# A change to a kernel

A Trainium2 kernel in raw Bass. Each change is traced through the code before it is run; then its result is given, and at the end why.

## The inputs

From the reference program:

~~~python
D_MODEL = 2048
BATCH = 1
SEQ = 256
DEPTH = 2
MEM_LEN = 256
EPS = 1e-6
ROPE_THETA = 10000.0
POOL_WINDOWS = (2, 4, 8, 16)
POOL_GROUPS = len(POOL_WINDOWS)
POOL_GC = D_MODEL // POOL_GROUPS
N_HEADS = 16
HEAD_DIM = D_MODEL // N_HEADS
IDX_HEADS = 16
IDX_DIM = 64
TOPK_MAX = 256
Q_BLOCK = 128
X_HEADS = 4
X_HEAD_DIM = 128
FFN_HIDDEN = ((8 * D_MODEL + 3 * 256 - 1) // (3 * 256)) * 256
ATTN_SPLITS = (N_HEADS * HEAD_DIM, HEAD_DIM, HEAD_DIM, IDX_HEADS * IDX_DIM, IDX_DIM, IDX_HEADS)
ATTN_IN = sum(ATTN_SPLITS)
N_POOL_LAYERS = (DEPTH + 1) // 2
N_ATTN_LAYERS = DEPTH // 2
HEAD_DIM_2 = 64
HALF_DIM = HEAD_DIM_2 // 2
N_MIXERS = 4
N_HEADS_PER_MIXER = 8
MIX_WIDTH = N_MIXERS * N_HEADS_PER_MIXER * HEAD_DIM_2
IN_COLS = 4 * MIX_WIDTH + N_HEADS_PER_MIXER
N_QK_NORMED = 3
RMS_EPS = 1e-6
DILATED_SEGMENTS = ((128, 1), (512, 4), (2048, 16))
MOBA_BLOCK = 256
MOBA_TOPK = 3
MOBA_Q_CHUNK = 64
NEG = -1e30
SCALE = HEAD_DIM_2 ** -0.5
_drawn_inputs = setup_inputs
def setup_inputs(seed=0):
    out = dict(first_inputs(seed))
    for name, value in second_inputs(seed + 1).items():
        if name != "x":
            out[name + "_2"] = value
    return out
def setup_inputs(seed=0):
    import zlib
    import numpy as np
    out = dict(_drawn_inputs(seed))
    spreads = {}
    factors = {'norm_xattn': 7.207,
     'norm_memory': 5.672,
     'norm_gain_2': 4.979,
     'q_norm_gain_2': 8.0,
     'k_norm_gain_2': 8.0}
    for name, (base, spread) in spreads.items():
        noise = np.random.default_rng([zlib.crc32(name.encode()), seed]).standard_normal(out[name].shape)
        drawn = base * np.exp(spread * noise) if base else spread * noise
        out[name] = jnp.asarray(drawn.astype(out[name].dtype))
    for name, factor in factors.items():
        out[name] = (out[name] * factor).astype(out[name].dtype)
    return out
~~~

## The kernel

This version passes the check below. Parts that the changes do not touch are left out, as marked.

~~~python
import numpy as np
import concourse.bass as bass
from concourse import mybir
from concourse.alu_op_type import AluOpType as ALU
from contextlib import ExitStack
F32 = mybir.dt.float32
F32R = mybir.dt.float32r
I32 = mybir.dt.int32
ACT = mybir.ActivationFunctionType
AX = mybir.AxisListType
P = 128
SEQ = 256
# ... lines 13 to 21 left out
CB = 512
# ... lines 23 to 37 left out
def program(nc, a):
    ctx = ExitStack()
    with ctx:
# ... lines 41 to 45 left out
        top = [base]
        def at(name, shape, off, dt=F32):
            return nc.alloc_sbuf_tensor_at(name, [P] + list(shape), dt, offset=off)
        def new(name, shape, dt=F32):
            off = top[0]
            top[0] += (4 * int(np.prod(shape)) + 31) // 32 * 32
            assert top[0] <= base + slab_bytes, (name, top[0] - base - slab_bytes)
            return at(name, shape, off, dt)
        x = new("x", [TB, D])
        actT_hi = new("actT_hi", [KT, SEQ], F32R)
        actT_lo = new("actT_lo", [KT, SEQ], F32R)
        w_raw = new("w_raw", [NS, UK * CB])
        w_hi = new("w_hi", [NS, UK * CB], F32R)
        w_lo = new("w_lo", [NS, UK * CB], F32R)
        SG = top[0]
        sg = new("sg", [TB, CB])
        hid = new("hid", [TB, CB])
        U = top[0]
        top[0] += 2 * HKT * SEQ * 4
        hidT_hi = at("hidT_hi", [HKT, SEQ], U, F32R)
        hidT_lo = at("hidT_lo", [HKT, SEQ], U + HKT * SEQ * 4, F32R)
        xn = at("xn", [TB, D], U)
        band = at("band", [4, 2, SEQ], U + 16384)
        pscale = at("pscale", [D], U + 65536)
        mem_s = at("mem_s", [TB, D], U + 49152)
        xkv = at("xkv", [TB, 1024], U + 45056)
        xkv1 = at("xkv1", [TB, 1024], U + 53248)
        xq = at("xq", [TB, 512], U + 24576)
        fgain = at("fgain", [D], U + 45056)
        ain = at("ain", [TB, ATTN_IN], U)
        def proj(r, m):
            return pall[:, 4 * r + m]
        kT = at("kT", [SEQ], U + 28672)
        kiT = at("kiT", [SEQ], U + 29696)
        selmask = at("selmask", [TB, SEQ], U + 30720)
        pall = at("pall", [16, TB, CB], U)
        yT_hi = at("yT_hi", [KT, SEQ], U + 16384, F32R)
        yT_lo = at("yT_lo", [KT, SEQ], U + 32768, F32R)
        SCR = U + 65536
        S2 = at("S2", [2, 4, SEQ], SCR)
        S3 = at("S3", [4, SEQ], SG + 4096)
        def S(n):
            return S3[:] if n % 3 == 2 else S2[:, n % 3]
        PT = at("PT", [2, 4, 2, P], SCR + 8192)
        qkT = at("qkT", [2, 4, SEQ], SCR + 16384)
        tmpA = at("tmpA", [2048], SCR)
        tmpB = at("tmpB", [2048], SCR + 8192)
# ... lines 93 to 103 stand in the diff
        gcols = new("gcols", [len(GAINS), KT])
        hgain = new("hgain", [2, 2, 3, 64])
        fbias = new("fbias", [2, TB, 8])
        pos = new("pos", [TB], I32)
        posf = new("posf", [TB])
        TABLES = top[0]
        sinT = new("sinT", [TB, 96])
        cosT = new("cosT", [TB, 96])
        ss = new("ss", [96])
        nv = new("nv", [96])
        rr = new("rr", [96])
        rt = new("rt", [96])
        rmem = new("rmem", [TB])
        rx = new("rx", [TB])
        fing = new("fing", [KT])
        nmx = new("nmx", [3, 4])
        sums = new("sums", [4, 4])
        rsum = new("rsum", [2, 4])
        wf = at("wf", [KT * 8], TABLES)
        wf_both = at("wf_both", [KT, 16], TABLES + KT * 8 * 4, F32R)
        fx = new("fx", [TB, 8])
        fl = new("fl", [TB, 8])
        lf = at("lf", [TB, 104], SG + 4096)
        sel = new("sel", [8], F32R)
        wis = at("wis", [TB, 16], SG + 1024)
        mx8 = new("mx8", [8])
        ncum = at("ncum", [SEQ], SG, F32R)
        fT = at("fT", [SEQ], SG + 2048)
        ang = at("ang", [TB, 96], U + 61440)
        rnd = at("rnd", [TB, 96], U + 62464)
        turnA = at("turnA", [256], SG + 1024)
        turnB = at("turnB", [256], SG + 3072)
        ropeA = at("ropeA", [1024], U + 32768)
        ropeB = at("ropeB", [1024], U + 36864)
        kidup = at("kidup", [TB, P], SCR)
        ixr = at("ixr", [2, 4, SEQ], SCR + 2048)
        isc = at("isc", [TB, SEQ], SCR + 10240)
        isw = at("isw", [SEQ], SCR + 12288)
        zero = at("zero", [SEQ], SCR + 13312)
        ps = ctx.enter_context(nc.psum_tensor("ps", [P, 8, 512], F32))
# ... lines 144 to 203 left out
        st_sp = sem("st_sp")
# ... lines 205 to 211 left out
        def add(name, wview, kts, pairs, cols, per_pair=2, width=CB):
# ... lines 213 to 223 left out
        add("kv0", wv(a["xattn_w_kv"][0]), [full] * 2, 1, two)
        add("pool", a["pool_w"].rearrange("l g (k p) n -> p (l g k) n", p=P), [four] * 4, 1, lambda i: (0,) * 4, 4)
        def add_xattn_ffn(l):
            add(f"xq{l}", wv(a["xattn_w_q"][l]), [full], 1, lambda i: (0,), 1)
            if l == 0:
                add("kv1", wv(a["xattn_w_kv"][1]), [full] * 2, 1, two)
            add(f"xo{l}", wv(a["xattn_w_o"][l]), [four] * 2, 2, two)
            add(f"fin{l}", wv(a["ffn_w_in"][l]), [full] * 2, HID // CB, lambda i: (i * CB, HID + i * CB))
            add(f"fout{l}", wv(a["ffn_w_out"][l]), [list(range(HKT))] * 2, 2, two)
        add_xattn_ffn(0)
        add("akv", wv(a["attn_w_in"][0]), [full] * 2, 1, lambda i: (4 * CB, 5 * CB))
        add("akv_end", wv(a["attn_w_in"][0]), [full], 1, lambda i: (6 * CB,), 1, ATTN_IN - 6 * CB)
        add("aq0", wv(a["attn_w_in"][0]), [full] * 2, 1, lambda i: (0, CB))
        add("aq1", wv(a["attn_w_in"][0]), [full] * 2, 1, lambda i: (2 * CB, 3 * CB))
        add("aout", wv(a["attn_w_out"][0]), [full] * 2, 2, two)
        add_xattn_ffn(1)
        for l in range(2):
            add(f"qk{l}", wv(a["w_in_2"][l]), [full] * 2, 2, lambda i: (2 * i * CB, (2 * i + 4) * CB))
            add(f"rest{l}", wv(a["w_in_2"][l]), [full] * NREST, 1, lambda i: tuple(c * CB for c in REST), NREST)
            add(f"out{l}", wv(a["w_out_2"][l]), [full] * 2, 2, two)
# ... lines 244 to 306 left out
        def dve_split(dve, us, i=0, body=0, first=False):
# ... lines 308 to 311 left out
            nc.vector.tensor_tensor(w_lo[:, v % NS], w_raw[:, v % NS], w_hi[:, v % NS].bitcast(F32),
                                    ALU.subtract).then_inc(w_lo_done, 1)
# ... lines 314 to 333 left out
        def pe_linear(pe, name, hi, lo, ready, ready0, k_off=0, mid=None, turned=None, unroll=False, rows=0):
            li = L[name]
            def body(i):
                for b in range(li.per_pair):
# ... lines 338 to 341 left out
                    for j in range(li.units):
# ... lines 343 to 348 left out
                        for kk in range(UK):
                            c = kk * li.width
                            for tb in range(TB):
                                if rows and i == 0 and b == 0 and j == 0 and kk == 0:
                                    pe.wait_ge(row_free[tb], rows)
                                for part, lhs in enumerate((hi, lo)):
                                    nc.tensor.matmul(
                                        ps[:, 2 * half + tb, 0:li.width], lhs[:, ks[kk], tb * P:(tb + 1) * P],
                                        w_hi[:, s, c:c + li.width],
                                        start=(j == 0 and kk == 0 and part == 0), stop=False)
                        pe.wait_ge(w_lo_done, us + 1 + i * li.body)
                        for kk in range(UK):
                            c = kk * li.width
                            for tb in range(TB):
                                mm = nc.tensor.matmul(
                                    ps[:, 2 * half + tb, 0:li.width], hi[:, ks[kk], tb * P:(tb + 1) * P],
                                    w_lo[:, s, c:c + li.width],
                                    start=False, stop=(j == li.units - 1 and kk == UK - 1))
                        mm.then_inc(w_used, 1)
# ... lines 368 to 373 left out
        def pe_rows(pe, name, hi, lo, k_off=0, ready=None, ready0=None, mid=None):
            li = L[name]
            def low(tb, j, s):
                for kk in range(UK):
                    k = UK * j + kk
                    mm = nc.tensor.matmul(ps[:, tb], hi[:, k + k_off, tb * P:(tb + 1) * P],
                                          w_lo[:, s, kk * CB:(kk + 1) * CB], start=False, stop=(k == KT - 1))
                return mm
            for e in range(li.per_pair):
                for j in range(li.units):
# ... lines 384 to 391 left out
                    for tb in range(TB):
# ... lines 393 to 396 left out
                        for kk in range(UK):
                            k = UK * j + kk
                            for part, lhs in enumerate((hi, lo)):
                                nc.tensor.matmul(ps[:, tb], lhs[:, k + k_off, tb * P:(tb + 1) * P],
                                                 w_hi[:, s, kk * CB:(kk + 1) * CB],
                                                 start=(k == 0 and part == 0), stop=False)
                        if not whole:
                            mm = low(tb, j, s)
                            if tb == 0:
                                mm.then_inc(row0_used, 1)
                    if whole:
                        pe.wait_ge(w_lo_done, us + 1)
                        for tb in range(TB):
                            mm = low(tb, j, s)
                    mm.then_inc(w_used, 1)
# ... lines 412 to 448 left out
        def vmark(ins):
            dve_n[0] += 1
            ins.then_inc(dve_step, 1)
        def vlink(ins):
            dve_n[0] += 1
            ins.then_inc(dve_step, 1)
            nc.vector.wait_ge(dve_step, dve_n[0])
# ... lines 456 to 478 left out
        def rstd(w, out=None):
            out = rr[:, 0:w] if out is None else out
            vlink(nc.vector.reciprocal(rr[:, 0:w], rt[:, 0:w]))
            vlink(nc.vector.tensor_tensor(rt[:, 0:w], rr[:, 0:w], rr[:, 0:w], ALU.mult))
            vlink(nc.vector.tensor_tensor(rt[:, 0:w], rt[:, 0:w], nv[:, 0:w], ALU.mult))
            vlink(nc.vector.tensor_scalar(rt[:, 0:w], rt[:, 0:w], -0.5, 1.5, ALU.mult, ALU.add))
            vlink(nc.vector.tensor_tensor(out, rr[:, 0:w], rt[:, 0:w], ALU.mult))
# ... lines 486 to 488 left out
        def dve_norm_steps(dve, name):
            n = NORMS.index(name)
            def variance():
                dve.wait_ge(sq_done, TB * (n + 1))
                nc.vector.tensor_scalar(nv[:, 0:TB], ss[:, 0:TB], 1.0 / D, EPS, ALU.mult, ALU.add).then_inc(var_done, 1)
# ... lines 494 to 496 left out
            def scales():
# ... lines 498 to 508 left out
                if name == "in0":
                    rstd(TB)
                    vlink(nc.vector.tensor_tensor(rx[:], rx[:], rr[:, 0:TB], ALU.mult))
# ... lines 512 to 521 left out
        RSTD = {n_: k + 1 for k, n_ in enumerate(n_ for n_ in NORMS if n_ not in ("mix0", "final"))}
# ... lines 523 to 541 left out
        def pe_turn(pe, name, src, ready, count, pool=False, part=None):
# ... lines 543 to 546 left out
            for c in range(*(part or (chunks,))):
# ... lines 548 to 551 left out
                for kk in range(2):
                    k = 2 * c + kk
                    if pool:
# ... lines 555 to 562 left out
                        mm = nc.tensor.matmul(out[:, o:o + P], src[:, 0, k * P:(k + 1) * P], band[:, g, 0, 0:P],
                                              start=True, stop=True)
                    else:
                        for h in range(TB):
# ... lines 567 to 569 left out
                            mm = nc.tensor.transpose(ps[:, 4 + c % 4, o:o + P], tile, ident[:])
                mm.then_inc(t_done, 1)
        def act_turn(act, name, gain=None, hi=None, k_off=0, part=None):
            t0, chunks = TS[name]
            hi = actT_hi if hi is None else hi
            if gain:
                act.wait_ge(gcols_in, 16)
            for c in range(*(part or (chunks,))):
                act.wait_ge(t_done, t0 + c + 1)
                k = 2 * c + k_off
                if gain is None:
                    nc.scalar.activation(hi[:, k:k + 2], ps[:, 4 + c % 4].rearrange("p (k t) -> p k t", k=2),
# ... lines 582 to 584 left out
                for kk in range(2):
                    ins = nc.scalar.activation(hi[:, k + kk], ps[:, 4 + c % 4, kk * SEQ:(kk + 1) * SEQ], ACT.Copy,
                                               scale=gcols[:, g, 2 * c + kk:2 * c + kk + 1])
                ins.then_inc(t_hi_done, 1)
        def dve_turn(dve, name, gain=None, hi=None, lo=None, k_off=0, part=None):
            t0, chunks = TS[name]
            hi, lo = (actT_hi, actT_lo) if hi is None else (hi, lo)
            for c in range(*(part or (chunks,))):
                dve.wait_ge(t_hi_done, t0 + c + 1)
                k = 2 * c + k_off
                if gain is None:
                    nc.vector.tensor_tensor(lo[:, k:k + 2], ps[:, 4 + c % 4].rearrange("p (k t) -> p k t", k=2),
                                            hi[:, k:k + 2].bitcast(F32), ALU.subtract).then_inc(t_lo_done, 1)
                    continue
                g = GAINS.index(gain)
                for kk in range(2):
                    ins = nc.vector.scalar_tensor_tensor(
                        out=lo[:, k + kk], in0=ps[:, 4 + c % 4, kk * SEQ:(kk + 1) * SEQ],
                        scalar=gcols[:, g, 2 * c + kk:2 * c + kk + 1],
                        in1=hi[:, k + kk].bitcast(F32), op0=ALU.mult, op1=ALU.subtract)
# ... lines 605 to 607 left out
        def pe_turn_x(pe, name, turned, i, b):
# ... lines 609 to 617 left out
            for c in range(2):
                for kk in range(2):
                    for h in range(TB):
                        o = kk * SEQ + h * P
                        k = 2 * c + kk
                        mm = nc.tensor.transpose(ps[:, 4 + 2 * p + c, o:o + P], stg[p][:, h, k * P:(k + 1) * P], ident[:])
                mm.then_inc(t_done, 1)
# ... lines 625 to 643 left out
        def dve_turn_x(dve, name, turned, i, b):
            t0 = TS[turned][0]
            e = block_no(name, i, b)
            for c in range(2):
                dve.wait_ge(t_hi_done, t0 + 2 * e + c + 1)
                for kk in range(2):
                    k = 2 * c + kk
                    hi, lo = x_home(turned, 4 * e + k)
                    ins = nc.vector.scalar_tensor_tensor(
                        out=lo, in0=ps[:, 4 + 2 * (b % 2) + c, kk * SEQ:(kk + 1) * SEQ], scalar=gain_of(turned, e, k),
                        in1=hi.bitcast(F32),
                        op0=ALU.mult, op1=ALU.subtract)
# ... lines 656 to 677 left out
        def dve_add_out(dve, name, turned):
            li = L[name]
            pool = name == "pool"
            def evac(i, b, used):
# ... lines 682 to 689 left out
                if pool:
                    sc = pscale[:, c0:c0 + CB].rearrange("p (o n) -> p o n", o=1).broadcast_to([P, TB, CB])
                    vlink(nc.vector.tensor_tensor(stg[b % 2][:], acc(b % 2), sc, ALU.mult))
                    nc.vector.tensor_tensor(stg[b % 2][:], xb, stg[b % 2][:], ALU.add).then_inc(stg_done, 1)
                else:
                    nc.vector.tensor_tensor(stg[b % 2][:], xb, acc(b % 2), ALU.add).then_inc(stg_done, 1)
# ... lines 696 to 709 left out
        def dve_last(dve, name):
            li = L[name]
            def evac(i, b, used):
                dve.wait_ge(w_used, used)
                xb = x[:, :, bass.ds(li.cols(i)[b], CB)]
                nc.vector.tensor_tensor(xb, xb, acc(b % 2), ALU.add).then_inc(acc_free[b % 2], 1)
# ... lines 716 to 722 left out
        def pe_ffn(pe, l):
            li = L[f"fin{l}"]
            h0 = NH * l
            def transposes(i):
                pe.wait_ge(hid_done, h0 + i)
                for j in range(4):
                    for h in range(TB):
                        mm = nc.tensor.transpose(ps[:, 4 + j // 2, (j % 2) * SEQ + h * P:(j % 2) * SEQ + (h + 1) * P],
                                                 hid[:, h, j * P:(j + 1) * P], ident[:])
                mm.then_inc(ht_done, 1)
            def body(i, first):
                for b in range(2):
# ... lines 735 to 744 left out
                    for j in range(li.units):
# ... lines 746 to 750 left out
                        for kk in range(UK):
                            k = UK * j + kk
                            for tb in range(TB):
                                for part, lhs in enumerate((actT_hi, actT_lo)):
                                    nc.tensor.matmul(
                                        ps[:, 2 * b + tb], lhs[:, k, tb * P:(tb + 1) * P],
                                        w_hi[:, s, kk * CB:(kk + 1) * CB], start=(k == 0 and part == 0), stop=False)
                        pe.wait_ge(w_lo_done, us + 1 + i * li.body)
                        for kk in range(UK):
                            k = UK * j + kk
                            for tb in range(TB):
                                mm = nc.tensor.matmul(
                                    ps[:, 2 * b + tb], actT_hi[:, k, tb * P:(tb + 1) * P],
                                    w_lo[:, s, kk * CB:(kk + 1) * CB], start=False, stop=(k == KT - 1))
                        mm.then_inc(w_used, 1)
# ... lines 766 to 802 left out
        def dve_ffn(dve, l):
            li = L[f"fin{l}"]
            h0 = NH * l
            def lo_part(i):
                dve.wait_ge(ht_hi_done, h0 + i)
                nc.vector.tensor_tensor(hidT_lo[:, bass.ds(4 * i - 4, 4)],
                                        ps[:, 4:6].rearrange("p b (j t) -> p (b j) t", j=2),
                                        hidT_hi[:, bass.ds(4 * i - 4, 4)].bitcast(F32), ALU.subtract)\
                    .then_inc(ht_lo_done, 1)
            def body(i, first):
# ... lines 813 to 823 left out
                for tb in range(TB):
                    ins = nc.vector.scalar_tensor_tensor(out=hid[:, tb], in0=ps[:, 2 + tb], scalar=rx[:, tb:tb + 1],
# ... lines 826 to 835 left out
        def pe_job(pe, job, psum=0):
# ... lines 837 to 843 left out
            for t, (src, col) in enumerate(job["src"]):
                mm = nc.tensor.transpose(ps[:, psum + col // 512, col % 512:col % 512 + P], src, ident[:])
            mm.then_inc(qt_done, 1)
# ... lines 847 to 851 left out
        def pe_scores(pe, un):
# ... lines 853 to 862 left out
            for h in range(4):
                o = ps[:, 2 + SLOT[h] // 2, (SLOT[h] % 2) * SEQ:(SLOT[h] % 2) * SEQ + nk]
                mm = nc.tensor.matmul(o, un["q"][h], un["k"][h], start=un["row"] is None,
                                      stop=un["row"] is None or h >= 2)
            mm.then_inc(sc_done, 1)
        def scores_ps(nk):
            return ps[:, 2:4].rearrange("p b (h n) -> p (b h) n", h=2)[:, :, 0:nk]
        def dve_scores(dve, un):
# ... lines 871 to 877 left out
            else:
                m = un["mask"].rearrange("p (o n) -> p o n", o=1).broadcast_to([P, 4, nk])
                nc.vector.scalar_tensor_tensor(out=out, in0=scores_ps(nk), scalar=un["scale"], in1=m,
                                               op0=ALU.mult, op1=ALU.add).then_inc(sc_read, 1)
# ... lines 882 to 891 left out
        def pe_probs(pe, un):
# ... lines 893 to 896 left out
            for h in range(4):
                for kb in range(nb):
                    t = h * nb + kb
                    mm = nc.tensor.transpose(ps[:, 4 + t // 4, (t % 4) * P:(t % 4 + 1) * P],
                                             S(n)[:, SLOT[h], kb * P:(kb + 1) * P], ident[:])
            mm.then_inc(pt_done, 1)
# ... lines 903 to 910 left out
        def pe_values(pe, un):
# ... lines 912 to 916 left out
            for h in range(4):
                for kb in range(nb):
                    t = h * nb + kb
                    mm = nc.tensor.matmul(ps[:, 6 + n % 2, h * hd:(h + 1) * hd], pt[:, t * P:(t + 1) * P],
                                          un["v"](h, kb), start=(kb == 0), stop=(kb == nb - 1))
            mm.then_inc(pv_done, 1)
        def dve_out(dve, un):
            n, hd = un["n"], un["hd"]
            dve.wait_ge(pv_done, n + 1)
            vlink(nc.vector.reciprocal(rsum[:, n % 2], sums[:, n % 4]))
# ... lines 927 to 1022 left out
        def head_ops(buf, which, h, lo, hi):
            return qkT[(h % 2) * 64:(h % 2) * 64 + 64, buf, 2 * which + h // 2, lo:hi]
        def mixer_units(l):
            out = []
            for t, (m, mask) in enumerate(((0, dilated), (2, causal), (3, causal))):
# ... lines 1028 to 1039 left out
                        out.append(dict(n=UN[0], keys=nk, hd=64, jobs=job["n"] + 1, new=[job] if tb == 0 else [],
                                        row=row, vals=in_rest(l, 8 + m), rown=l + 1,
                                        q=[head_ops(job["buf"], 0, h, tb * P, (tb + 1) * P) for h in range(4)],
                                        k=[head_ops(job["buf"], 1, h, 0, nk) for h in range(4)],
                                        mask=mask[:, tb, 0:nk], scale=0.125,
                                        v=lambda h, kb, m=m, c0=c0: proj(2, m)[:, kb, c0 + h * 64:c0 + (h + 1) * 64],
                                        out=proj(0, m)[:, tb, c0:c0 + 256].rearrange("p (h d) -> p h d", h=4)))
                        UN[0] += 1
            return out
        stages = {}
        stages["x0"] = xattn_units()
        stages["dj"] = dsa_jobs()
        stages["ix_end"] = JN[0]
        stages["dsa"] = dsa_units()
        stages["x1"] = xattn_units()
        for l in range(2):
            stages[f"m{l}"] = mixer_units(l)
        PIECES = range(4)
        def piece(q):
            p = 2 * (q % 2)
            return q // 2, p, stZ[:, p:p + 2], stW[:, p:p + 2], (q // 2) * 256 + p * 64
        def pe_stick_z(pe, l, q):
            g, p, _, _, _ = piece(q)
            buf = stages[f"s{l}"][g]["buf"]
            if q == 0:
                pe.wait_ge(qt_copied, stages[f"s{l}"][1]["n"] + 1)
            if q >= 2:
                pe.wait_ge(y_st, 4 * l + q - 1)
            for hh in range(2):
                h = p + hh
                nc.tensor.matmul(ps[:, 4 + p + hh, 0:256], head_ops(buf, 1, h, 0, P), head_ops(buf, 0, h, 0, SEQ),
                                 start=True, stop=True)
                mm = nc.tensor.matmul(ps[:, 4 + p + hh, 256:384], head_ops(buf, 1, h, P, SEQ),
                                      head_ops(buf, 0, h, P, SEQ), start=True, stop=True)
            mm.then_inc(st_z, 1)
        def pe_stick_r(pe, l, q):
            g, p, Z, W, _ = piece(q)
            pe.wait_ge(st_sp, 4 * l + q + 1)
# ... lines 1078 to 1086 stand in the diff
            pe.wait_ge(st_a, 4 * l + q + 1)
            for hh in range(2):
                v = [proj(2, 1)[:, kb, c0 + hh * 64:c0 + (hh + 1) * 64] for kb in range(2)]
                o0, o1 = (ps[:, 4 + p, tb * P + hh * 64:tb * P + (hh + 1) * 64] for tb in range(2))
                nc.tensor.matmul(o0, Z[:, hh, 0:P], v[0], start=True, stop=True)
                nc.tensor.matmul(o1, Z[:, hh, P:2 * P], v[0], start=True, stop=False)
                mm = nc.tensor.matmul(o1, Z[:, hh, 256:384], v[1], start=False, stop=True)
            mm.then_inc(st_o, 1)
        def pe_stick(pe, l, pos_):
            steps = {45: (pe_stick_z, 0), 47: (pe_stick_z, 1), 50: (pe_stick_r, 0), 52: (pe_stick_r, 1),
                     53: (pe_stick_v, 0), 55: (pe_stick_v, 1), 56: (pe_stick_z, 2), 58: (pe_stick_z, 3),
                     60: (pe_stick_r, 2), 62: (pe_stick_r, 3), 63: (pe_stick_v, 2), 65: (pe_stick_v, 3)}
            if pos_ == 43:
                pe.wait_ge(row_free[1], in_rest(l, 5))
                pe.wait_ge(o_done, stages[f"m{l}"][7]["n"] + 1)
            if pos_ in (43, 44):
                pe_job(pe, stages[f"s{l}"][pos_ - 43], psum=6)
            if pos_ == 53:
                pe.wait_ge(row_free[1], in_rest(l, 9))
            if pos_ in steps:
                step, q = steps[pos_]
                step(pe, l, q)
        def dve_stick(dve, l, pos_):
            def scores(q):
                g, p, Z, W, _ = piece(q)
                dve.wait_ge(st_z, 4 * l + q + 1)
                m = strictT[:].rearrange("p (o n) -> p o n", o=1).broadcast_to([P, 2, 384])
                vlink(nc.vector.scalar_tensor_tensor(out=Z, in0=ps[:, 4 + p:6 + p, 0:384], scalar=0.125, in1=m,
                                                     op0=ALU.mult, op1=ALU.add))
                nc.vector.scalar_tensor_tensor(out=W, in0=Z, scalar=-1.0, in1=Z, op0=ALU.mult,
                                               op1=ALU.min).then_inc(st_neg, 1)
# ... lines 1118 to 1125 stand in the diff
                nc.vector.tensor_tensor(Z, Z, ps[:, 2:4, 0:384], ALU.subtract).then_inc(st_d, 1)
            def out(q):
                g, p, Z, W, c0 = piece(q)
                dve.wait_ge(st_o, 4 * l + q + 1)
                nc.vector.tensor_copy(proj(0, 1)[:, :, c0:c0 + P],
                                      ps[:, 4 + p, 0:SEQ].rearrange("p (t n) -> p t n", t=2)).then_inc(y_st, 1)
            steps = {45: [(scores, 0)], 47: [(scores, 1)], 48: [(softplus, 0)], 50: [(weights, 0), (softplus, 1)],
                     52: [(weights, 1)], 53: [(out, 0)], 55: [(out, 1)], 56: [(scores, 2)], 58: [(scores, 3)],
                     59: [(softplus, 2)], 60: [(weights, 2)], 61: [(softplus, 3)], 62: [(weights, 3)],
                     63: [(out, 2)], 65: [(out, 3)]}
            for step, q in steps.get(pos_, []):
                step(q)
        def act_stick(act, l, pos_):
            def logs(q):
                g, p, Z, W, _ = piece(q)
                act.wait_ge(st_neg, 4 * l + q + 1)
                alink(nc.scalar.activation(W, W, ACT.Exp))
                nc.scalar.activation(W, W, ACT.Ln, bias=1.0).then_inc(st_ln, 1)
            def weights(q):
                g, p, Z, W, _ = piece(q)
                act.wait_ge(st_d, 4 * l + q + 1)
                nc.scalar.activation(Z, Z, ACT.Exp).then_inc(st_a, 1)
            steps = {46: (logs, 0), 48: (logs, 1), 51: (weights, 0), 53: (weights, 1), 57: (logs, 2), 59: (logs, 3),
                     61: (weights, 2), 63: (weights, 3)}
            if pos_ in (43, 44):
                act_job(act, stages[f"s{l}"][pos_ - 43], psum=6)
            if pos_ in steps:
                step, q = steps[pos_]
                step(q)
        def pe_beside_kv1(pe, pos_):
            units = stages["x0"]
            if pos_ == 0:
                pe_job(pe, units[0]["keys_job"], psum=6)
            if pos_ == 1:
                pe.wait_ge(row_free[1], ROWS["xq0"] + 1)
                pe_job(pe, units[0]["new"][0], psum=4)
            for s, un in zip((2, 4), units):
# ... lines 1163 to 1191 left out
        def pe_mixers(pe, l, pos_):
# ... lines 1193 to 1214 left out
            if pos_ in Y_TURNS:
                t = Y_TURNS.index(pos_)
                pe.wait_ge(y_gated, 3 * l + t + 1)
                pe_turn(pe, f"y{l}", pall, o_done, units[-1]["n"] + 1, part=(2 * t, 2 * t + 2))
        Y_TURNS = (88, 90, 93)
        def act_mixers(act, l, pos_):
# ... lines 1221 to 1228 left out
            if pos_ in Y_TURNS:
                t = Y_TURNS.index(pos_)
                act_turn(act, f"y{l}", None, yT_hi, part=(2 * t, 2 * t + 2))
        def dve_mixers(dve, l, pos_):
# ... lines 1233 to 1237 left out
            if pos_ in Y_TURNS:
                t = Y_TURNS.index(pos_)
                dve_turn(dve, f"y{l}", None, yT_hi, yT_lo, part=(2 * t, 2 * t + 2))
# ... lines 1241 to 1270 left out
        def rope(t1, t2, cos, sin, ta, tb_, eng=nc.vector, mark=vmark, link=vlink):
# ... lines 1272 to 1277 left out
            mark(eng.tensor_tensor(t1, t1, tb_, ALU.subtract))
            link(eng.tensor_tensor(t2, t2, ta, ALU.add))
# ... lines 1280 to 1296 left out
        def dve_angles(dve):
            dve.wait_ge(angles_in, 32)
            vlink(nc.vector.tensor_copy(posf[:], pos[:]))
            for tb in range(TB):
                vlink(nc.vector.tensor_scalar(ang[:, tb], inv[:], posf[:, tb:tb + 1], None, ALU.mult))
            vlink(nc.vector.tensor_scalar(rnd[:], ang[:], 1 / TWO_PI, MAGIC, ALU.mult, ALU.add))
            vlink(nc.vector.tensor_scalar(rnd[:], rnd[:], -MAGIC, None, ALU.add))
            for c in (C1, C2, C3):
                vlink(nc.vector.scalar_tensor_tensor(out=ang[:], in0=rnd[:], scalar=-c, in1=ang[:], op0=ALU.mult,
                                                     op1=ALU.add))
# ... lines 1307 to 1311 left out
        def dve_cosines(dve):
            dve.wait_ge(sin_done, 1)
            vlink(nc.vector.tensor_tensor(cosT[:], cosT[:], cosT[:], ALU.mult))
            vlink(nc.vector.tensor_scalar(cosT[:], cosT[:], -2.0, 1.0, ALU.mult, ALU.add))
        def cos_of(lo, hi):
            return lambda tb: cosT[:, tb, lo:hi]
        def sin_of(lo, hi):
            return lambda tb: sinT[:, tb, lo:hi]
        def dsa_index_in(dve):
# ... lines 1321 to 1324 left out
            for q in range(2):
                vmark(nc.vector.tensor_copy(kidup[:, :, q * 64:(q + 1) * 64], ain[:, :, KI0:KI0 + 64]))
            vmark(nc.vector.memset(zero[:], 0.0))
            vlink(nc.vector.tensor_scalar(wis[:], ain[:, :, WI0:WI0 + 16], 1.0 / 32, None, ALU.mult))
            dve.sem_inc(nat_done, 1)
        def pe_index(pe, pos_):
# ... lines 1331 to 1334 left out
            if 12 <= pos_ < 20:
# ... lines 1336 to 1342 left out
                for h in range(4):
# ... lines 1344 to 1346 left out
                    mm = nc.tensor.matmul(ps[:, b, c:c + nk],
                                          qiT[lo:lo + 64, hd // 2, tb * P:(tb + 1) * P], kiT[lo:lo + 64, 0:nk],
                                          start=True, stop=True)
                mm.then_inc(ix_done, 1)
# ... lines 1351 to 1362 left out
        def dve_index(dve, pos_):
# ... lines 1364 to 1369 left out
            for h in range(4):
                w = wis[:, tb, 4 * g + h:4 * g + h + 1]
                first = zero[:, 0:nk] if g == 0 and h == 0 else isc[:, tb, 0:nk]
                ins = nc.vector.scalar_tensor_tensor(out=isc[:, tb, 0:nk], in0=ixr[:, t % 2, SLOT[h], 0:nk], scalar=w,
                                                     in1=first, op0=ALU.mult, op1=ALU.add)
                if h < 3:
                    vlink(ins)
            ins.then_inc(ix_added, 1)
            dve.wait_ge(ix_added, t + 1)
        def dsa_select(dve):
            for tb in range(TB):
                nk = (tb + 1) * P
                sc = isc[:, tb, 0:nk]
                vlink(nc.vector.tensor_tensor(sc, sc, causal[:, tb, 0:nk], ALU.add))
                for q in range(TOPK // 8):
                    src = sc if q == 0 else isw[:, 0:nk]
                    vlink(nc.vector.max(mx8[:], src))
                    vlink(nc.vector.match_replace(isw[:, 0:nk], mx8[:], src, TAKEN))
                    yield
                vlink(nc.vector.tensor_scalar(isw[:, 0:nk], isw[:, 0:nk], TAKEN / 2, NEG, ALU.is_gt, ALU.mult))
                vlink(nc.vector.tensor_tensor(selmask[:, tb, 0:nk], isw[:, 0:nk], causal[:, tb, 0:nk], ALU.add))
# ... lines 1391 to 1403 left out
        def heads_square(dve, l, t, r, tmp):
# ... lines 1405 to 1410 left out
            vmark(nc.vector.tensor_tensor(v, proj_view(r, m), proj_view(r, m), ALU.mult))
        def heads_sum(dve, l, t, r, tmp):
            c = 32 * t + 16 * r
            dve.wait_ge(dve_step, dve_n[0])
            vlink(nc.vector.tensor_reduce(ss[:, c:c + 16], tmp.rearrange("p (h d) -> p h d", h=16), AX.X, ALU.add))
            if r == 1:
                b = slice(32 * t, 32 * t + 32)
                nc.vector.tensor_scalar(nv[:, b], ss[:, b], 1.0 / 64, EPS, ALU.mult, ALU.add).then_inc(hvar_done, 1)
# ... lines 1419 to 1422 left out
        def heads_root(dve, l, t):
            b = slice(32 * t, 32 * t + 32)
            dve.wait_ge(hsqrt_done, 3 * l + t + 1)
            vlink(nc.vector.reciprocal(rr[:, b], rt[:, b]))
            vlink(nc.vector.tensor_tensor(rt[:, b], rr[:, b], rr[:, b], ALU.mult))
            vlink(nc.vector.tensor_tensor(rt[:, b], rt[:, b], nv[:, b], ALU.mult))
            vlink(nc.vector.tensor_scalar(rt[:, b], rt[:, b], -0.5, 1.5, ALU.mult, ALU.add))
            vlink(nc.vector.tensor_tensor(rr[:, b], rr[:, b], rt[:, b], ALU.mult))
        def heads_scale(dve, l, t, r):
# ... lines 1432 to 1434 left out
            vlink(nc.vector.tensor_tensor(v, v, rb, ALU.mult))
        def heads_gain(dve, l, t, r):
            v = proj_view(r, NORMED[t])
            for tb in range(TB):
                g = over_heads(hgain[:, l, r, t], 8, 64)
                (vmark if tb == 0 else vlink)(nc.vector.tensor_tensor(v[:, tb], v[:, tb], g, ALU.mult))
# ... lines 1441 to 1450 left out
            if step in (5, 7):
                heads_scale(dve, l, t, (step - 5) // 2)
            if step in (6, 8):
                heads_gain(dve, l, t, (step - 6) // 2)
        def pool_heads(pool, l):
            for t, m in enumerate((0, 2)):
                pool.wait_ge(normed, 3 * l + t + 1)
                for r in range(2):
                    for _ in rope_heads(proj(r, m), 0, 8, 64, lambda tb: cs2[:, 0, tb], lambda tb: cs2[:, 1, tb],
                                        (turnA, turnB), eng=nc.gpsimd, mark=plink, link=plink):
                        pass
                pool.sem_inc(m_turned, 1)
        hvar_done = sem("hvar_done")
        hsqrt_done = sem("hsqrt_done")
        def forget_parts(act, dve, l):
            if act:
                act.wait_ge(wf_in, 16 * (l + 1))
                if l:
                    act.wait_ge(f_done, l)
                nc.scalar.activation(wf_both[:, :, 0:8], wf[:].rearrange("p (k n) -> p k n", n=8), ACT.Copy)\
                    .then_inc(wf_hi_done, 1)
            if dve:
                dve.wait_ge(wf_hi_done, l + 1)
                nc.vector.tensor_tensor(wf_both[:, :, 8:16], wf[:].rearrange("p (k n) -> p k n", n=8),
                                        wf_both[:, :, 0:8].bitcast(F32), ALU.subtract).then_inc(wf_lo_done, 1)
        def pe_forget(pe, l, pos_):
            if pos_ == 1:
                pe.wait_ge(wf_lo_done, l + 1)
                for k in range(KT):
                    nc.tensor.matmul(ps[0:16, 4, 0:SEQ], wf_both[:, k], actT_hi[:, k], start=(k == 0), stop=False)
                    mm = nc.tensor.matmul(ps[0:8, 4, 0:SEQ], wf_both[:, k, 0:8], actT_lo[:, k], start=False,
                                          stop=(k == KT - 1))
                mm.then_inc(f_done, 1)
            if pos_ == 5:
                pe.wait_ge(f_copied, l + 1)
                for tb in range(TB):
                    mm = nc.tensor.transpose(ps[:, 5, tb * 16:(tb + 1) * 16], fT[0:16, tb * P:(tb + 1) * P],
                                             ident[0:16, 0:16])
                mm.then_inc(f_turned, 1)
            if pos_ == 13:
                pe.wait_ge(lf_done, l + 1)
                nc.tensor.matmul(ps[0:104, 6, 0:SEQ], lf[:, 0], tri[:], start=True, stop=False)
                nc.tensor.matmul(ps[0:104, 6, P:SEQ], lf[:, 1], tri[:, 0:P], start=False, stop=True)\
                    .then_inc(cum_done, 1)
        def act_forget(act, l, pos_):
            if pos_ == 9:
                act.wait_ge(fx_done, l + 1)
                alink(nc.scalar.activation(fl[:], fl[:], ACT.Exp))
                nc.scalar.activation(fl[:], fl[:], ACT.Ln, bias=1.0).then_inc(fl_done, 1)
        def dve_forget(dve, l, pos_):
            if pos_ == 3:
                dve.wait_ge(f_done, l + 1)
                nc.vector.tensor_copy(fT[0:16, :], ps[0:16, 4, 0:SEQ]).then_inc(f_copied, 1)
                vlink(nc.vector.memset(lf[:], 0.0))
            if pos_ == 7:
                dve.wait_ge(f_turned, l + 1)
                for tb in range(TB):
                    vlink(nc.vector.scalar_tensor_tensor(out=fx[:, tb], in0=ps[:, 5, tb * 16:tb * 16 + 8],
                                                         scalar=rx[:, tb:tb + 1], in1=fbias[:, l, tb],
                                                         op0=ALU.mult, op1=ALU.add))
                    vlink(nc.vector.scalar_tensor_tensor(out=fx[:, tb], in0=ps[:, 5, tb * 16 + 8:tb * 16 + 16],
                                                         scalar=rx[:, tb:tb + 1], in1=fx[:, tb],
                                                         op0=ALU.mult, op1=ALU.add))
                nc.vector.scalar_tensor_tensor(out=fl[:], in0=fx[:], scalar=-1.0, in1=fx[:], op0=ALU.mult,
                                               op1=ALU.min).then_inc(fx_done, 1)
            if pos_ == 11:
                dve.wait_ge(fl_done, l + 1)
                for c in range(0, 104, 32):
                    ins = nc.vector.scalar_tensor_tensor(out=lf[:, :, c:c + 8], in0=fx[:], scalar=0.0, in1=fl[:],
                                                         op0=ALU.min, op1=ALU.subtract)
                ins.then_inc(lf_done, 1)
            if pos_ == 15:
                dve.wait_ge(cum_done, l + 1)
                vlink(nc.vector.tensor_scalar(ncum[0:104, :], ps[0:104, 6, 0:SEQ], -8.0, None, ALU.mult))
                for r in (32, 96):
                    ins = nc.vector.scalar_tensor_tensor(out=ncum[r:r + 8, :], in0=ps[r:r + 8, 6, 0:SEQ], scalar=-8.0,
                                                         in1=ncum[r:r + 8, :].bitcast(F32), op0=ALU.mult,
                                                         op1=ALU.subtract)
                ins.then_inc(ncum_done, 1)
        PROJ = {}
        for n_ in ("akv_end", "aq0", "aq1", "xq1", "qk0", "qk1"):
            PROJ[n_] = len(PROJ) + 1
        CONSTS = [("causal", causal[:]), ("dilated", dilated[:]), ("tri", tri[:]), ("low", low[:]),
# ... lines 1534 to 1587 left out
        def _(pe):
            pe.wait_ge(ident_in, 16)
            pe_turn(pe, "mem", mem_s, mem_in[0], 16, part=(0, 2))
            for m in range(1, 4):
                owed["pe"].append(((0, 1, 3)[m - 1], lambda m=m: pe_turn(pe, "mem", mem_s, mem_in[m], 16,
                                                                         part=(2 * m, 2 * m + 2))))
# ... lines 1594 to 1621 left out
            pe_turn(pe, "ay", ain, o_done, n_dsa, part=(0, 4))
            owed["pe"] += [(t, lambda t=t: pe_turn(pe, "ay", ain, o_done, n_dsa, part=(4 + 2 * t, 6 + 2 * t)))
# ... lines 1624 to 1626 left out
            for l in range(2):
# ... lines 1628 to 1636 left out
                owed["pe"].append((1, lambda l=l, n=last_unit: pe_turn(pe, f"y{l}", pall, o_done, n + 1, part=(6, 8))))
# ... lines 1638 to 1640 left out
        def _(act):
            act_split(act, 0, first=True)
            act_turn(act, "mem", "mem", part=(0, 2))
            act_split(act, 1, first=True)
            act_split(act, 2, first=True)
            act_turn(act, "mem", "mem", part=(2, 4))
            act_split(act, 3, first=True)
            owed["act"] += [(1, lambda: act_turn(act, "mem", "mem", part=(4, 6))),
                            (3, lambda: act_turn(act, "mem", "mem", part=(6, 8)))]
# ... lines 1650 to 1686 left out
            act_turn(act, "ay", None, hidT_hi, YT, part=(0, 4))
            owed["act"] += [(t, lambda t=t: act_turn(act, "ay", None, hidT_hi, YT, part=(4 + 2 * t, 6 + 2 * t)))
# ... lines 1689 to 1692 left out
            for l in range(2):
# ... lines 1694 to 1709 left out
                owed["act"].append((1, lambda l=l: act_turn(act, f"y{l}", None, yT_hi, part=(6, 8))))
# ... lines 1711 to 1715 left out
        def _(dve):
# ... lines 1717 to 1719 left out
                .then_inc(fing_done, 1)
            dve.wait_ge(ident_in, 16)
            vlink(nc.vector.tensor_copy(sel[0:104], ident[0:104, 104:112]))
            for r in range(0, 104, 32):
                vmark(nc.vector.tensor_copy(sel[r:r + 8], ident[r:r + 8, r:r + 8]))
            dve_turn(dve, "mem", "mem", part=(0, 2))
            dve_split(dve, 1, first=True)
            dve_split(dve, 2, first=True)
            dve_turn(dve, "mem", "mem", part=(2, 4))
            dve_split(dve, 3, first=True)
            owed["dve"] += [(1, lambda: dve_turn(dve, "mem", "mem", part=(4, 6))),
                            (3, lambda: dve_turn(dve, "mem", "mem", part=(6, 8)))]
            owed["dve"] += dve_norm_steps(dve, "mem") + [(7, lambda: dve_angles(dve))]
            norm = dve_norm_steps(dve, "mix0")
            def in_kv0(i, b, j):
                if b == 1 and j == 1:
                    dve_cosines(dve)
                for at_, step in norm:
                    if b == 1 and at_ == j:
                        step()
            split_turns(dve, dve_split, "kv0", mid=in_kv0)
            dve_turn(dve, "mix0", "mix0", hidT_hi, hidT_lo, YT)
            dve_add_out(dve, "pool", "xattn0")
            owed["dve"] += dve_norm_steps(dve, "xattn0")
            dve_rows(dve, "xq0")
            dve_rows(dve, "kv1", mid=lambda pos_: dve_beside_kv1(dve, pos_))
            def xo_ffn(l):
                dve_add_out(dve, f"xo{l}", f"ffn{l}")
                owed["dve"] += dve_norm_steps(dve, f"ffn{l}")
                dve_ffn(dve, l)
            xo_ffn(0)
            def xattn(l):
                owed["dve"] += dve_norm_steps(dve, f"xattn{l}")
                split_turns(dve, dve_split, f"xq{l}")
                dve_attend(dve, stages[f"x{l}"])
                dve_turn(dve, f"xy{l}", None, hidT_hi, hidT_lo, YT)
                xo_ffn(l)
            def beside(work, steps):
# ... lines 1758 to 1763 stand in the diff
            index_in = dsa_index_in(dve)
            def in_aq0(i, b, j):
                if b == 0:
                    beside(index_in, 3)
                dve_index(dve, 8 * b + j)
            split_turns(dve, dve_split, "aq0", mid=in_aq0)
            select = dsa_select(dve)
            def in_aq1(i, b, j):
                dve_index(dve, 16 + 8 * b + j)
                if 8 * b + j >= 4:
                    beside(select, 2)
            split_turns(dve, dve_split, "aq1", mid=in_aq1)
            beside(select, 100)
            dve.sem_inc(nat_done, 1)
            dve_attend(dve, stages["dsa"])
            dve_turn(dve, "ay", None, hidT_hi, hidT_lo, YT, part=(0, 4))
            owed["dve"] += [(t, lambda t=t: dve_turn(dve, "ay", None, hidT_hi, hidT_lo, YT,
                                                     part=(4 + 2 * t, 6 + 2 * t))) for t in range(2)]
            dve_add_out(dve, "aout", "xattn1")
            xattn(1)
            owed["dve"] += dve_norm_steps(dve, "final")
            for l in range(2):
                owed["dve"] += dve_norm_steps(dve, f"in{l}")
                forget_parts(None, dve, l)
                def in_qk_dve(i, b, j):
                    pos_ = 16 * i + 8 * b + j
                    dve_forget(dve, l, pos_ - 8)
                    steps = {9: (0, 0), 10: (0, 1), 17: (0, 2), 18: (0, 3), 20: (0, 4), 21: (0, 5), 22: (0, 6),
                             23: (0, 7), 24: (0, 8), 25: (1, 0), 26: (1, 1)}
                    if pos_ in steps:
                        dve_heads(dve, l, *steps[pos_])
                split_turns(dve, dve_split, f"qk{l}", mid=in_qk_dve, unroll=True)
                def in_rest_dve(pos_):
                    steps = {1: (1, 2), 2: (1, 3), 4: (1, 4), 5: (1, 5), 6: (1, 6), 7: (1, 7), 8: (1, 8),
                             49: (2, 0), 51: (2, 1), 56: (2, 2), 57: (2, 3), 60: (2, 4), 61: (2, 5), 62: (2, 6),
                             63: (2, 7), 64: (2, 8)}
                    dve_mixers(dve, l, pos_)
                    dve_stick(dve, l, pos_)
# ... lines 1802 to 1805 left out
                owed["dve"].append((1, lambda l=l: dve_turn(dve, f"y{l}", None, yT_hi, yT_lo, part=(6, 8))))
# ... lines 1807 to 1810 left out
def shape_constants():
# ... lines 1812 to 1823 left out
    c["tri"] = np.concatenate([(s[:, None] <= s[None, :]), np.ones((P, P))], axis=1).astype(f)
    c["low"] = (s[:, None] >= s[None, :]).astype(f)
# ... lines 1826 to 1868 left out
~~~

## The check

Each version is built for the chip and then run in the instruction-level simulator with its race detector on. The run must end, and the outputs must be finite and agree with the reference within bounds. A version can fail by a data race, a semaphore race, a deadlock, NaN or inf, wrong values, a read of memory that it has not written, or a refusal by the build. The simulator fills memory that was never written with NaN and refuses most reads of bytes that still belong to an earlier tile.

## Change 1, to the kernel above

~~~diff
--- before.py
+++ after.py
@@ -93,11 +93,15 @@
         qiT = at("qiT", [8, SEQ], SCR + 16384)
         stZ = at("stZ", [4, 384], SCR)
         stW = at("stW", [4, 384], SCR + 6144)
+        stW_lo = at("stW_lo", [4, 384], SCR + 6144, F32R)
+        stW_hi = [at("stW_hi0", [2, 384], SCR + 12288, F32R), at("stW_hi1", [2, 384], SG + 4096, F32R)]
         ident = new("ident", [P])
         causal = new("causal", [TB, SEQ])
         dilated = new("dilated", [TB, SEQ])
         tri = new("tri", [2 * P])
         low = new("low", [P])
+        ones_r = at("ones_r", [P], top[0] - 3 * 512 + 512, F32R)
+        low_r = at("low_r", [P], top[0] - 512, F32R)
         strictT = new("strictT", [384])
         cs2 = new("cs2", [2, TB, 32])
         inv = new("inv", [96])
@@ -1078,9 +1082,12 @@
             if q >= 1:
                 pe.wait_ge(st_d, 4 * l + q)
             for hh in range(2):
-                nc.tensor.matmul(ps[:, 2 + hh, 0:256], low[:], W[:, hh, 0:256], start=True, stop=False)
-                nc.tensor.matmul(ps[:, 2 + hh, 128:256], tri[:, P:2 * P], W[:, hh, 256:384], start=False, stop=True)
-                mm = nc.tensor.matmul(ps[:, 2 + hh, 256:384], low[:], W[:, hh, 256:384], start=True, stop=True)
+                parts = (stW_hi[p // 2], stW_lo[:, p:p + 2])
+                for n, part in enumerate(parts):
+                    nc.tensor.matmul(ps[:, 2 + hh, 0:384], low_r[:], part[:, hh], start=(n == 0), stop=False)
+                for n, part in enumerate(parts):
+                    mm = nc.tensor.matmul(ps[:, 2 + hh, 128:256], ones_r[:], part[:, hh, 256:384], start=False,
+                                          stop=(n == 1))
             mm.then_inc(st_r, 1)
         def pe_stick_v(pe, l, q):
             g, p, Z, W, c0 = piece(q)
@@ -1118,8 +1125,10 @@
             def softplus(q):
                 g, p, Z, W, _ = piece(q)
                 dve.wait_ge(st_ln, 4 * l + q + 1)
-                nc.vector.scalar_tensor_tensor(out=W, in0=Z, scalar=0.0, in1=W, op0=ALU.max,
-                                               op1=ALU.add).then_inc(st_sp, 1)
+                hi = stW_hi[p // 2]
+                vmark(nc.vector.scalar_tensor_tensor(out=hi[:], in0=Z, scalar=0.0, in1=W, op0=ALU.max, op1=ALU.add))
+                vlink(nc.vector.scalar_tensor_tensor(out=W, in0=Z, scalar=0.0, in1=W, op0=ALU.max, op1=ALU.add))
+                nc.vector.tensor_tensor(stW_lo[:, p:p + 2], W, hi[:].bitcast(F32), ALU.subtract).then_inc(st_sp, 1)
             def weights(q):
                 g, p, Z, W, _ = piece(q)
                 dve.wait_ge(st_r, 4 * l + q + 1)
@@ -1758,6 +1767,8 @@
                 for _ in range(steps):
                     next(work, None)
             dve.wait_ge(consts_in, 16 * len(CONSTS))
+            vmark(nc.vector.tensor_copy(low_r[:], low[:]))
+            vlink(nc.vector.tensor_copy(ones_r[:], tri[:, P:2 * P]))
             owed["dve"] += dve_norm_steps(dve, "mix1")
             split_turns(dve, dve_split, "akv")
             split_turns(dve, dve_split, "akv_end")
~~~

### Trace

1. Hunks in order.
- Hunk 1: adds `stW_lo` (F32R, on the bytes of `stW`), `stW_hi0` at SCR + 12288, `stW_hi1` at SG + 4096, `ones_r` at `top[0] - 1024`, `low_r` at `top[0] - 512`.
- Hunk 2: `pe_stick_r` goes from three fp32 matmuls per head to four F32R ones; banks 2 and 3, semaphores `st_sp`, `st_d`, `st_r`.
- Hunk 3: `softplus` goes from one VectorE instruction to three; writes `hi`, `W`, `stW_lo`; two more `dve_step` counts.
- Hunk 4: two in-place copies into `low_r` and `ones_r` after `consts_in`.

2. Addresses. `tri` takes 1024 bytes and `low` 512. With T = `top[0]` after `low`, `tri` is [T-1536, T-512) and `low` is [T-512, T). `ones_r` starts at T-1024, exactly `tri[:, P:2 * P]`; `low_r` is exactly `low`. `top[0]` does not move. `stW` spans SCR + 6144 to SCR + 12288. `stW_hi0` (2·384·4 = 3072 bytes) spans SCR + 12288 to 15360, short of `qkT` at SCR + 16384, inside the old `PT`/`tmpB` range (8192 to 16384). `stW_hi1` spans SG + 4096 to SG + 7168: with TB = 2, `sg` is 4096 bytes, so this lies on `hid`, `S3` and `lf`, and is clear of `ncum` (SG), `fT` (SG + 2048) and `turnB` (SG + 3072 to 4096).

3. In-place copies. Both follow `dve.wait_ge(consts_in, 16 * len(CONSTS))`, so the constants have landed. Source and destination coincide exactly, not partially. The values 0 and 1 are exact under any rounding. The two copies touch disjoint bytes, and the `vlink` waits for `dve_step` to reach the count that includes the `vmark`. Every later `st_sp` increment comes after that wait, so `pe.wait_ge(st_sp, 4 * l + q + 1)` orders the PE reads of `low_r` and `ones_r`.

4. Does `tri` keep another reader? `pe_forget` at 13 runs `matmul(ps[0:104, 6, 0:SEQ], lf[:, 0], tri[:], ...)`, whose upper half was just rewritten with the same ones. It waits on `lf_done`, a VectorE increment later than the copy's `vlink`, so it is ordered. These are fixed-address tensors from `alloc_sbuf_tensor_at`, not pool tiles; the bytes were written and hold 1.0.

5. `softplus(0)`, l = 0, position 48, p = 0. It waits for `st_ln` ≥ 1. Instruction one reads Z and W and writes `stW_hi0`. Instruction two reads Z and W and overwrites W, with only a `vmark` between. Question: is that write-after-read on W unordered? Both are on VectorE, whose queue the Trainium skill, PSUM — Partial Sum Buffer, gives as strict FIFO. The stale cases measured in the Trainium skill, VectorE: DVE Perf Modes, are reads after writes, and instruction two reads nothing instruction one writes. Both stream the same elements at the same rate, so the later write trails the earlier read. This pair has no semaphore between them and remains the weakest spot. Instruction three reads W and `hi`; the `vlink` before it waits for count n+2, covering both writes. It is in place with exact overlap, all operands start at partition 0, and none is in PSUM.

6. Arithmetic. hi = round(sp), W = sp, lo = sp − hi. Old result: columns 0:256 = lowᵀW[0:256], columns 128:256 gain onesᵀW[256:384], columns 256:384 = lowᵀW[256:384]. New result: lowᵀ(hi + lo) over 0:384, then onesᵀ(hi + lo)[256:384] onto 128:256. The sums are the same. hi + lo leaves only the rounding of lo.

7. PSUM flags, hh = 0, bank 2. Matmul one has `start=True`: it clears the bank's bits and sets columns 0:384. Matmul two adds on 0:384; three and four add on 128:256, where the bits are set. 384 ≤ 512 columns. `stop` is set only on the last matmul over 128:256; per the Trainium skill, PSUM — Partial Sum Buffer, that flag has no effect on the chip, and matmuls complete in program order, so `st_r` on the last one covers all eight. hh = 1 repeats this in bank 3. Both operands are F32R and were last written under their F32R names. The wait `st_d` ≥ 4l + q for banks 2 and 3 is unchanged.

8. Reuse of `stW_hi0` across pieces. p = 0, 2, 0, 2 for q = 0..3, so `p // 2` = 0, 1, 0, 1. `softplus(2)` at 59 rewrites `stW_hi0`, read by `pe_stick_r(0)`. VectorE ran `weights(0)` at 50 after `dve.wait_ge(st_r, 1)`, which closes it. `softplus(3)` at 61 follows `weights(1)` at 52, `st_r` ≥ 2. For l = 1, q = 0 follows `weights(3)` of layer 0, `st_r` ≥ 4. `scores(2)` writing W over `stW_lo` at 56 is covered by the same wait.

9. Does `stW_hi0` collide with `PT`? `stW` already covers PT slot 0 (8192 to 12288); slot 1 (12288 to 16384) is new. The PE waits at 43 for `o_done` ≥ unit 7's n + 1. `o_done` comes from `dve_out`, after `pv_done`, so the PT reads of units up to 7 have ended; `softplus(0)` follows through `st_z`, `st_neg`, `st_ln`. For later units, `S2` covers SCR to SCR + 8192, which takes in `stZ`, still read at 65, so those units come after the stick phase. The last reader of `stW_hi0` is `pe_stick_r(2)` at 60, and a later PT copy must wait on PE transposes issued after it. The unit schedule and the PT copy are in left-out lines.

10. Does it collide with `tmpB`? In `in_rest_dve`, head steps (2, 0) at 49, (2, 1) at 51, (2, 2) at 56 and (2, 3) at 57 fall inside the stick phase, while `stW_hi0` is live from 48 to 50 and 59 to 60. A squared tile is TB·512·4 = 4096 bytes. `tmpA` from its start lies on `stZ` and `tmpB` from its start on `stW[:, 1:4]`, both live then, so t = 2 cannot use those. `tmpB[1024:2048]` (SCR + 12288) or `hid` (SG + 4096) would fit the size, and either would clash with a `stW_hi` tile. The choice of `tmp` is left out; the printed lines show no such write.

11. `stW_hi1` on `S3` and `lf`. The last `S3` readers are `pe_probs` of units up to 7, done before `o_done`. `lf` is read at `pe_forget` 13, closed by `dve.wait_ge(cum_done, l + 1)`; layer 1's `memset(lf)` follows `st_r` ≥ 4. A later `S3` write comes from VectorE after `weights(3)`.

12. Deadlock: the new waits are VectorE waiting on its own `dve_step`, counted in program order at build time; `st_sp` still rises once per piece.

13. Weighing. No printed line shows a certain fault. Possible ones, in order of meeting: the unwaited write-after-read on W at 48, then the unseen `tmp` of step 10. The riskiest new access is the write to `stW_hi0`, closed by `pe.wait_ge(o_done, stages[f"m{l}"][7]["n"] + 1)` and `dve.wait_ge(st_r, 4 * l + q + 1)`. The forecast is a pass, with a data race the likeliest alternative.

Verdict before the run: it passes the check (chance of passing: 57 in 100).

### Result

The version read memory that it had not written, or went out of bounds.

~~~text
RuntimeError: Attempt to read data for sbuf tensor tri_89 (id: 47) accessed memory that's potentially conflicting with
  - ones_r_91 (line 48, 
~~~

## Trying a fix

The message refuses a read through `tri_89` because bytes of it belong to `ones_r_91`; it is cut after "(line 48,". The `low` copy and the `tri` copy read bytes that the constant loads wrote under those names. Then `nc.vector.tensor_copy(ones_r[:], tri[:, P:2 * P])` makes [T-1024, T-512) the property of `ones_r`. Later `pe_forget`, at position 13, reads all of `tri[:]`, [T-1536, T-512), upper half included. Step 4 met this reader but cleared it by value and order; ownership decides. The new copy set it off. A repair has to read the ones through `ones_r` and only the first half through `tri`. A separate `ones_r`, on other bytes that are dead at the time, would also do. No other printed compute instruction reads `low` or the upper half of `tri` after the copies.

~~~diff
--- before.py
+++ after.py
@@ -1499,5 +1499,6 @@
             if pos_ == 13:
                 pe.wait_ge(lf_done, l + 1)
-                nc.tensor.matmul(ps[0:104, 6, 0:SEQ], lf[:, 0], tri[:], start=True, stop=False)
+                nc.tensor.matmul(ps[0:104, 6, 0:P], lf[:, 0], tri[:, 0:P], start=True, stop=True)
+                nc.tensor.matmul(ps[0:104, 6, P:SEQ], lf[:, 0], ones_r[:].bitcast(F32), start=True, stop=False)
                 nc.tensor.matmul(ps[0:104, 6, P:SEQ], lf[:, 1], tri[:, 0:P], start=False, stop=True)\
                     .then_inc(cum_done, 1)
~~~

Each read now uses the name that last wrote its bytes, and `bitcast(F32)` keeps the matmul in fp32 with `lf`. The second `start=True` clears the bits of bank 6 but not the finished columns 0:P; the last matmul then adds on P:SEQ, whose bits are set. `cum_done` still rises once. The stick phase was not yet reached, so the unseen `tmp` of step 10 or the unwaited pair on W may still fail; a pass is likelier. Chance of passing: 73 in 100.

The patched version passed the check.

The run confirms the cause and that the fp32 view of `ones_r` is accepted; it was not run on a chip. The patch only quiets the check: the matmuls take the same bytes in the same order of events and give the same sums. It gives up no part of the change and costs one extra matmul per layer. The cause's "has to read the ones through `ones_r`" is too strong, since a separate home would also do.

## Why change 1 failed

The rule comes from the message and the check's description: in most reads, bytes last written under one tensor's name may not be read under another's, even when they hold the same values. Before the change, the full read of `tri` was safe because no printed instruction wrote those bytes under another name after the constant load.

The copy is ordered before the read through `vlink` and `lf_done` and rewrites ones with ones, so only the checker objects; neither version was run on a chip.

The trace in hindsight. Step 4 reached the faulty line and dismissed it: "These are fixed-address tensors from `alloc_sbuf_tensor_at`, not pool tiles; the bytes were written and hold 1.0." It assumed without support that the ownership rule spares fixed-address tensors, and it tested only order and value. Step 7 applied that very test ("last written under their F32R names") to the new operands but not to the old reader.

Step 13's "No printed line shows a certain fault" is therefore false. It also named the write to `stW_hi0` as the riskiest new access, but the write that led to the refusal was the copy into `ones_r`. Its two possible faults, the write-after-read on W and the `tmp` clash, did not occur: the patched version leaves those lines alone and passed the simulator.

To carry over. When a change overlays a new tensor name on part or all of an existing SBUF tensor and writes through it, list every later read under the old name and check whether its range covers those bytes with no write under the old name in between. The checker refuses most such reads, even for fixed-address tensors, with ordering in place and equal values.
